# A change to a kernel

A Trainium2 kernel in raw Bass. Each change is traced through the code before it is run; then its result is given, and at the end why.

## The inputs

From the reference program:

~~~python
D_MODEL = 1024
BATCH = 1
SEQ = 512
DEPTH = 1
CTX_LEN = 256
GRID_W = 64
RET_HEADS = 8
RET_DK = 64
RET_DV = 64
QK_WIDTH = RET_HEADS * RET_DK
RET_WIDTH = RET_HEADS * RET_DV
RET_CHUNK = 128
ROPE_PAIRS_PER_AXIS = RET_DK // 4
ROPE_BASE = 10000.0
FNET_GROUPS = 4
FNET_GROUP_DIM = 128
FNET_WIDTH = FNET_GROUPS * FNET_GROUP_DIM
MIX_WIDTH = RET_WIDTH + FNET_WIDTH
Q_OFF = 0
K_OFF = Q_OFF + QK_WIDTH
V_OFF = K_OFF + QK_WIDTH
G_OFF = V_OFF + RET_WIDTH
F_OFF = G_OFF + RET_WIDTH
IN_WIDTH = F_OFF + FNET_WIDTH
PEER_HEADS = 8
PEER_D_KEY = 256
PEER_N_KEYS = 128
PEER_N_EXPERTS = PEER_N_KEYS * PEER_N_KEYS
PEER_TOPK = 16
PEER_BLOCK = 128
N_MOD = 6
EPS = 1e-6
kernel_name = 'hybrid_retention_fnet_peer_dit_layer'
_drawn_inputs = setup_inputs
def setup_inputs(seed: int = 0) -> dict:
    key = jax.random.key(seed)
    ks = jax.random.split(key, 24)
    f32 = jnp.float32
    def nrm(k, shape, scale):
        return jax.random.normal(k, shape, f32) * scale
    def gain(k, shape):
        return 1.0 + 0.05 * jax.random.normal(k, shape, f32)
    base_decay = -(5.0 + jnp.arange(RET_HEADS, dtype=f32)) * np.float32(np.log(2.0))
    return {
        'x': nrm(ks[0], (BATCH, SEQ, D_MODEL), 1.0),
        'c': nrm(ks[1], (BATCH, D_MODEL), 1.0),
        'ctx': nrm(ks[2], (BATCH, CTX_LEN, D_MODEL), 1.0),
        'c_ctx': nrm(ks[3], (D_MODEL,), 1.0),
        'w_ada': nrm(ks[4], (DEPTH, D_MODEL, N_MOD * D_MODEL), 0.5 * D_MODEL ** -0.5),
        'b_ada': nrm(ks[5], (DEPTH, N_MOD * D_MODEL), 0.01),
        'norm_pre_mix': gain(ks[6], (DEPTH, D_MODEL)),
        'norm_post_mix': gain(ks[7], (DEPTH, D_MODEL)),
        'w_in': nrm(ks[8], (DEPTH, D_MODEL, IN_WIDTH), D_MODEL ** -0.5),
        'ret_decay_fwd': base_decay[None, :] + nrm(ks[9], (DEPTH, RET_HEADS), 0.05),
        'ret_decay_bwd': base_decay[None, :] + nrm(ks[10], (DEPTH, RET_HEADS), 0.05),
        'ret_norm_gain': gain(ks[11], (DEPTH, RET_WIDTH)),
        'w_out': nrm(ks[12], (DEPTH, MIX_WIDTH, D_MODEL), MIX_WIDTH ** -0.5),
        'norm_pre_ffn': gain(ks[13], (DEPTH, D_MODEL)),
        'norm_post_ffn': gain(ks[14], (DEPTH, D_MODEL)),
        'peer_w_query': nrm(ks[15], (DEPTH, D_MODEL, PEER_HEADS * PEER_D_KEY), D_MODEL ** -0.5),
        'peer_sub_keys_1': nrm(ks[16], (DEPTH, PEER_N_KEYS, PEER_D_KEY // 2), (PEER_D_KEY // 2) ** -0.5),
        'peer_sub_keys_2': nrm(ks[17], (DEPTH, PEER_N_KEYS, PEER_D_KEY // 2), (PEER_D_KEY // 2) ** -0.5),
        'peer_u': nrm(ks[18], (DEPTH, PEER_N_EXPERTS, D_MODEL), D_MODEL ** -0.5),
        'peer_v': nrm(ks[19], (DEPTH, PEER_N_EXPERTS, D_MODEL), D_MODEL ** -0.5),
    }
def setup_inputs(seed=0):
    import zlib
    import numpy as np
    out = dict(_drawn_inputs(seed))
    spreads = {}
    factors = {'norm_post_ffn': 3.984}
    for name, (base, spread) in spreads.items():
        noise = np.random.default_rng([zlib.crc32(name.encode()), seed]).standard_normal(out[name].shape)
        drawn = base * np.exp(spread * noise) if base else spread * noise
        out[name] = jnp.asarray(drawn.astype(out[name].dtype))
    for name, factor in factors.items():
        out[name] = (out[name] * factor).astype(out[name].dtype)
    return out
~~~

## The kernel

This version passes the check below. Parts that the changes do not touch are left out, as marked.

~~~python
from contextlib import ExitStack
import numpy as np
import concourse.bass as bass
from concourse import mybir
F32 = mybir.dt.float32
F32R = mybir.dt.float32r
U32 = mybir.dt.uint32
F16 = mybir.dt.float16
ALU = mybir.AluOpType
ACT = mybir.ActivationFunctionType
AX = mybir.AxisListType.X
P = 128
D = 1024
KC = D // P
N = 512
TB = N // P
NCTX = 256
CB = NCTX // P
GRID_W = 64
HEADS = 8
DH = 64
PAIRS = HEADS // 2
# ... lines 23 to 55 left out
def build(nc, x, ctxt, cols, w_ada, w_in, w_out, w_q, keys, u_t, v_nat, rope, dft, dft_small, ident_in,
# ... lines 57 to 60 left out
    with es:
# ... lines 62 to 64 left out
        K = 1024
# ... lines 66 to 90 left out
        dec_rows = at("dec_rows", rA + 12 * K, [PAIRS, 2, P])
        ck_w = at("ck_w", rA + 16 * K, [2, CB, W512])
        state = [at("state_fwd", rA + 24 * K, [TB, PAIRS, P]), at("state_bwd", rF, [TB, PAIRS, P])]
# ... lines 94 to 96 left out
        ada_w = [at(f"ada_w{k}", rE + 8 * K * k if k < 4 else rF + 8 * K * (k - 4), [2 * D]) for k in range(KC)]
        mod_rows = at("mod_rows", rI, [2 * D])
# ... lines 99 to 112 left out
        scores = at("scores", rE, [HEADS, N])
# ... lines 114 to 117 left out
        cx = at("cx", rJ + 8 * K, [CB, D])
# ... lines 119 to 129 left out
        cv_sb = at("cv_sb", rG + 8 * K, [CB, W512])
        ck_sb = at("ck_sb", rG + 12 * K, [CB, W512])
        cT_hi = at("cT_hi", rB, [KC, NCTX], F32R)
        cT_lo = at("cT_lo", rB + 8 * K, [KC, NCTX], F32R)
        qT = at("qT", rB, [PAIRS, N])
        kT = at("kT", rB + 8 * K, [PAIRS, N])
        f_hi = at("f_hi", rI, [TB, W512], F32R)
        f_lo = at("f_lo", rI + 8 * K, [TB, W512], F32R)
        ret_hi = at("ret_hi", rI, [PAIRS, N], F32R)
        ret_lo = at("ret_lo", rI + 8 * K, [PAIRS, N], F32R)
        ret_sq = at("ret_sq", rI + 12 * K, [2, N])
        ret_rs = at("ret_rs", rA + 16 * K, [PAIRS, N])
        mix_r = at("mix_r", rF, [PAIRS, N])
# ... lines 143 to 153 left out
        ident = small("ident", [P])
        rope_sb = small("rope_sb", [TB, ROPE_KINDS, 32])
        csil = small("csil", [KC, 2])
# ... lines 157 to 171 left out
        ck_pos = small("ck_pos", [2, CB])
        ck_dec = small("ck_dec", [2, CB, HEADS])
# ... lines 174 to 177 left out
        chunk_dec = small("chunk_dec", [2, PAIRS])
# ... lines 179 to 182 left out
        mask = at("mask", tv_at, [HEADS, P])
# ... lines 184 to 195 left out
        ps = es.enter_context(nc.psum_tensor("ps", [P, 8, 512], F32))
# ... lines 197 to 199 left out
        ada_in = [sem(f"ada_in{k}") for k in range(KC)]
        part_in = [sem(f"part_in{i}") for i in range(PART_RING)]
        raw_in = [sem(f"raw_in{i}") for i in range(RAW)]
        ada_used, split_hi, split_lo, split_used = (
            sem("ada_used"), sem("split_hi"), sem("split_lo"), sem("split_used"))
        iotas, silu_done, lg_step = sem("iotas"), sem("silu_done"), sem("lg_step")
        ada_done, rows_out, modc_done, part_done = sem("ada_done"), sem("rows_out"), sem("modc_done"), sem("part_done")
# ... lines 207 to 216 left out
        dft1_done, y_r, y_l, dft2_done, four_r, four_l = (
            sem("dft1_done"), sem("y_r"), sem("y_l"), sem("dft2_done"), sem("four_r"), sem("four_l"))
        ret_step, ret_act, st_done, st_taken = sem("ret_step"), sem("ret_act"), sem("st_done"), sem("st_taken")
        kw_done, st_scaled, exp_step = sem("kw_done"), sem("st_scaled"), sem("exp_step")
        ckd_done, ckw_done = sem("ckd_done"), sem("ckw_done")
# ... lines 222 to 224 left out
        rsq_done, rsum_done, rms_done, rrt_done, rinv_done, normed, mixr_done, ret_r, ret_l = (
            sem("rsq_done"), sem("rsum_done"), sem("rms_done"), sem("rrt_done"), sem("rinv_done"), sem("normed"),
# ... lines 227 to 274 left out
        def _(sp):
# ... lines 276 to 287 left out
            for kc in range(KC):
                sp.dma_start(ada_w[kc][:], w_ada[kc * P:(kc + 1) * P, 0:2 * D]).then_inc(ada_in[kc], 16)
# ... lines 290 to 378 left out
        def _(pool):
# ... lines 380 to 383 left out
            pool.iota(ck_pos[:, 0, :], [[-P, CB]], base=NCTX - 1, channel_multiplier=-1,
                      allow_small_or_imprecise_dtypes=True).then_inc(iotas, 1)
            pool.iota(ck_pos[:, 1, :], [[P, CB]], base=0, channel_multiplier=1,
# ... lines 387 to 403 left out
            pool.wait_ge(dft1_done, 8)
# ... lines 405 to 421 left out
        def _(act):
# ... lines 423 to 425 left out
            act.dma_start(ident[:], ident_in).then_inc(ident_ld, 16)
# ... lines 427 to 430 left out
            act.activation(csil[:].rearrange("p c t -> p (c t)"), colp[:, C_C:C_BADA], ACT.Silu).then_inc(silu_done, 1)
# ... lines 432 to 443 left out
            squares([(cx[:, tb, :], TB + tb) for tb in range(CB)], None, TB)
            act.wait_ge(ms_done, 1)
            act.activation(rs[:, 0:6], ss[:, 0:6], ACT.Sqrt).then_inc(rt_done, 1)
# ... lines 447 to 452 left out
            act.wait_ge(ada_done, 1)
            act.activation(mod_rows[0:2, 0:D], ps[0:2, 0:2, :].rearrange("p a n -> p (a n)"),
                           ACT.Copy).then_inc(rows_out, 1)
            def round_unit(n):
                s = n
                raw_ready(act, n)
                if s < SPLIT:
                    act.wait_ge(ada_used, s + 1)
                if 20 <= s < 20 + SPLIT:
                    act.wait_ge(*((ret_done, 2), (ret_done, 4), (st_done, 2), (st_done, 2))[s - 20])
                if s >= SPLIT:
                    act.wait_ge(*unit_used(s - SPLIT))
                act.activation(ws_hi[s % SPLIT][:], raw[:, n % RAW, :], ACT.Copy).then_inc(split_hi, 1)
            def take_piece(p):
# ... lines 467 to 472 left out
                for cb in range(CB if p < 2 else 0):
                    src = ps[:, c_banks[p][cb], :]
                    act.activation([ck_sb, cv_sb][p][:, cb, :], src, ACT.Copy,
                                   scale=[DH ** -0.5, 1.0][p]).then_inc(proj_taken, 1)
            for p in range(n_proj):
                for j in range(4):
                    round_unit(4 * p + j)
# ... lines 480 to 502 left out
            round_dft(2)
            round_dft(3)
            act.wait_ge(tail_in, 32)
            act.activation(dfs_hi[:], dfs_raw[:], ACT.Copy).then_inc(dft_r, 1)
            take_piece(n_proj - 1)
            act.wait_ge(ckd_done, 4)
            act.activation(ck_dec[:], ck_dec[:], ACT.Exp).then_inc(ret_act, 1)
            act.activation(chunk_dec[:].rearrange("p d c -> p (d c)"), lg[:, 0:2 * PAIRS], ACT.Exp,
                           scale=float(P)).then_inc(ret_act, 1)
            act.wait_ge(expo_done, HEADS)
            act.activation(mask[:], mask[:], ACT.Exp).then_inc(mask_done, 1)
            def round_y(g):
                for t in range(2):
                    act.wait_ge(dft1_done, 2 * g + t + 1)
                    if g >= 2:
                        act.wait_ge(dft2_done, g - 1)
                    act.activation(y_hi[:, g % 2, t, :], ps[:, 2 * g + t, :], ACT.Copy).then_inc(y_r, 1)
            def round_four(g):
                act.wait_ge(dft2_done, g + 1)
                act.activation(four_hi[:, g, :], ps[:, 2 * g, :], ACT.Copy).then_inc(four_r, 1)
            round_y(0)
            round_y(1)
            round_four(0)
            round_y(2)
            round_four(1)
            round_y(3)
            round_four(2)
            round_four(3)
            if upto < 3:
                return
            def square(c2):
                act.wait_ge(ret_done, c2 + 1)
                if c2 >= 2:
                    act.wait_ge(rsum_done, c2 - 1)
                act.activation(ret_sq[:, c2 % 2, :], ps[:, 2 * c2 + 1, :], ACT.Square).then_inc(rsq_done, 1)
            act.wait_ge(dft1_done, 8)
            act.wait_ge(iotas, 7)
            for c2 in range(PAIRS):
# ... lines 541 to 555 stand in the diff
            round_unit(22)
            round_ret(0)
            round_ret(1)
            round_unit(23)
            round_ret(2)
            round_ret(3)
            if upto < 4:
                return
            for m in range(4):
                round_unit(24 + m)
            act.wait_ge(mixr_done, PAIRS)
            for r in range(2):
                for a in range(2):
                    act.wait_ge(gg_sum, 2 * r + a + 1)
                    act.activation(gg[:, r, a * 512:a * 512 + 512], ps[:, 4 * r + 2 * a + 1, :],
                                   ACT.Copy).then_inc(gg_step, 1)
            def square_y(tb):
                act.wait_ge(y_whole, tb + 1)
                if tb:
                    act.wait_ge(ysq_done, tb)
                act.activation(junk2[:, 0, :], y_banks[:, tb, :], ACT.Square,
                               accum_out=ss[:, tb:tb + 1]).then_inc(ysq_done, 1)
            def root_y(tb):
                act.wait_ge(yms_done, tb + 1)
                act.activation(rs[:, tb:tb + 1], ss[:, tb:tb + 1], ACT.Sqrt).then_inc(yrt_done, 1)
            def square_x(tb):
                act.wait_ge(x2_done[1 - tb // 2], tb % 2 + 1)
                if tb:
                    act.wait_ge(xsq_done, tb)
                act.activation(junk2[:, 1, :], x2[:, tb, :], ACT.Square, accum_out=ss[:, 4 + tb:5 + tb]).then_inc(xsq_done, 1)
            def root_x(tb):
                act.wait_ge(xms_done, tb + 1)
                act.activation(rs[:, 4 + tb:5 + tb], ss[:, 4 + tb:5 + tb], ACT.Sqrt).then_inc(xrt_done, 1)
            for m in range(3):
                round_unit(28 + m)
            for tb in range(TB):
                square_y(tb)
                root_y(tb)
# ... lines 594 to 603 left out
            for m in range(2 * PH):
                if m >= 3:
                    round_unit(28 + m)
# ... lines 607 to 673 left out
            def root(tb):
                act.wait_ge(fms_done, tb + 1)
                act.activation(rs[:, tb:tb + 1], ss[:, tb:tb + 1], ACT.Sqrt).then_inc(frt_done, 1)
# ... lines 677 to 684 left out
        def _(dve):
# ... lines 686 to 696 left out
            lgs(dve.reciprocal(lgt[:, 5, :], lgt[:, 3, :]))
# ... lines 698 to 705 left out
            dve.reciprocal(rs[:, 0:6], rs[:, 0:6]).then_inc(rs_done, 1)
# ... lines 707 to 709 left out
            for tb in range(CB):
                dve.tensor_scalar(cx[:, tb, :], cx[:, tb, :], rs[:, TB + tb:TB + tb + 1], None, ALU.mult).then_inc(xn_done, 1)
            msteps = [0]
            def modulation(bank, bada, gain):
                sh = ps[:, bank, 0:2 * KC].rearrange("p (c t) -> p c t", t=2)
                sc = ps[:, bank, 2 * KC:4 * KC].rearrange("p (c t) -> p c t", t=2)
                dve.tensor_tensor(mod_b[:], sh, colp[:, bada:bada + KC].unsqueeze(2).broadcast_to([P, KC, 2]),
                                  ALU.add).then_inc(mod_step, 1)
                dve.tensor_tensor(mod_t[:], sc, colp[:, bada + KC:bada + 2 * KC].unsqueeze(2).broadcast_to([P, KC, 2]),
# ... lines 719 to 721 left out
                dve.scalar_tensor_tensor(mod_a[:], mod_t[:], 1.0,
                                         colp[:, gain:gain + KC].unsqueeze(2).broadcast_to([P, KC, 2]),
# ... lines 724 to 729 left out
            dve.wait_ge(ada_done, 1)
            dve.tensor_copy(mod_rows[0:2, D:2 * D], ps[0:2, 2:4, :].rearrange("p a n -> p (a n)")).then_inc(rows_out, 1)
# ... lines 732 to 736 left out
            def rest_unit(n):
                dve.wait_ge(split_hi, n + 1)
                dve.tensor_tensor(ws_lo[n % SPLIT][:], raw[:, n % RAW, :], ws_hi[n % SPLIT][:].bitcast(F32),
                                  ALU.subtract).then_inc(split_lo, 1)
# ... lines 741 to 750 left out
            def add_parts(i):
                for u in part_group(i):
                    g, kc = divmod(u, KC)
                    dve.wait_ge(part_in[u % PART_RING], 16 * (u // PART_RING + 1))
                    if kc == 0:
                        dve.tensor_scalar(part_acc[g][:], part_w[u % PART_RING][:], csil[:, kc, 0:1], None,
                                          ALU.mult).then_inc(part_done, 1)
                    else:
                        dve.wait_ge(part_done, u)
                        dve.scalar_tensor_tensor(part_acc[g][:], part_w[u % PART_RING][:], csil[:, kc, 0:1],
                                                 part_acc[g][:], ALU.mult, ALU.add).then_inc(part_done, 1)
            for j in range(4):
                if j == 0:
                    rest_unit(0)
# ... lines 765 to 768 left out
                if j < 3:
                    rest_unit(j + 1)
# ... lines 771 to 773 left out
            def rope_all(t, kind):
                for tb in range(TB):
                    s = tb % 2
                    src = t[:, tb, :].rearrange("p (h a r) -> p h a r", h=HEADS, a=2)
                    one = rope_tmp[:, s, 0, :].rearrange("p (h a r) -> p h a r", h=HEADS, a=2)
                    two = rope_tmp[:, s, 1, :].rearrange("p (h a r) -> p h a r", h=HEADS, a=2)
                    def table(k):
                        return rope_sb[:, tb, kind + k, :].unsqueeze(1).broadcast_to([P, HEADS, 32])
# ... lines 782 to 792 left out
            for p in range(n_proj + 1):
                for j in range(4 if 0 < p < n_proj else 0):
                    rest_unit(4 * p + j)
# ... lines 796 to 817 left out
                if p == 4:
                    dve.wait_ge(proj_taken, 20)
                    rope_all(q_sb, 0)
            if upto < 2:
                return
            for m in range(4):
                dve.wait_ge(dft_r, m + 1)
                dve.tensor_tensor(dft_lo[:, 2 * m:2 * m + 2, :], dft_raw[:, 2 * m:2 * m + 2, :],
                                  dft_hi[:, 2 * m:2 * m + 2, :].bitcast(F32), ALU.subtract).then_inc(dft_l, 1)
            dve.wait_ge(dft_r, 5)
            dve.tensor_tensor(dfs_lo[:], dfs_raw[:], dfs_hi[:].bitcast(F32), ALU.subtract).then_inc(dft_l, 1)
            def rest_y(g):
                for t in range(2):
                    dve.wait_ge(y_r, 2 * g + t + 1)
                    dve.tensor_tensor(y_lo[:, g % 2, t, :], ps[:, 2 * g + t, :], y_hi[:, g % 2, t, :].bitcast(F32),
                                      ALU.subtract).then_inc(y_l, 1)
            def rest_four(g):
                dve.wait_ge(four_r, g + 1)
                dve.tensor_tensor(four_lo[:, g, :], ps[:, 2 * g, :], four_hi[:, g, :].bitcast(F32),
                                  ALU.subtract).then_inc(four_l, 1)
            dve.wait_ge(iotas, 7)
            for d in range(2):
                for jb in range(CB):
                    dve.tensor_scalar(ck_dec[:, d, jb, :], lg[:, 8 + 8 * d:16 + 8 * d], ck_pos[:, d, jb:jb + 1], None,
                                      ALU.mult).then_inc(ckd_done, 1)
            dve.tensor_scalar(r_fwd[:], delta[:], 0.0, None, ALU.max).then_inc(ret_step, 1)
            dve.tensor_scalar(r_bwd[:], delta[:], -1.0, 0.0, ALU.mult, ALU.max).then_inc(ret_step, 1)
            dve.wait_ge(ret_step, 2)
            for h in range(HEADS):
                dve.tensor_scalar(mask[:, h, :], r_bwd[:], lg[:, 16 + h:17 + h], None, ALU.mult).then_inc(exp_step, 1)
            for h in range(HEADS):
                dve.wait_ge(exp_step, h + 1)
                dve.scalar_tensor_tensor(mask[:, h, :], r_fwd[:], lg[:, 8 + h:9 + h], mask[:, h, :], ALU.mult,
                                         ALU.add).then_inc(expo_done, 1)
            def by_heads(t):
                return t.rearrange("p (h e) -> p h e", h=HEADS)
            def weighted_key(d, n):
                c = n if d == 0 else TB - 1 - n
# ... lines 856 to 861 stand in the diff
            weighted_key(0, 0)
            rest_y(1)
            weighted_key(0, 1)
            rest_four(0)
            weighted_key(0, 2)
            rest_y(2)
            weighted_key(1, 0)
            rest_four(1)
# ... lines 870 to 887 stand in the diff
                dve.tensor_tensor(scores[:, h, :].rearrange("p (c n) -> p c n", c=TB),
                                  ps[:, 2 * (h % 3), :].rearrange("p (c n) -> p c n", c=TB),
                                  mask[:, h, :].unsqueeze(1).broadcast_to([P, TB, P]), ALU.mult).then_inc(msc_done, 1)
            def blocks_of(t, a):
                return t[64 * a:64 * a + 64].rearrange("p (c m) -> p c m", c=PAIRS)[:, :, 64 * a:64 * a + 64]
            def scan(d):
                dve.wait_ge(st_done, d + 1)
                dve.wait_ge(iotas, 13)
                dve.wait_ge(ret_act, 2)
                for n in range(TB):
                    new = state[d][:, n, :, :].rearrange("p c m -> p (c m)")
                    if n:
                        dve.wait_ge(st_taken, 2 * (TB * d + n))
                        dve.tensor_tensor(state[d][:, n, :, :], state[d][:, n - 1, :, :],
                                          chunk_dec[:, d, :].unsqueeze(2).broadcast_to([P, PAIRS, P]),
                                          ALU.mult).then_inc(st_scaled, 1)
                        dve.wait_ge(st_scaled, (TB - 1) * d + n)
                    for a in range(2):
                        own = blocks_of(ps[:, 1 + 2 * n, :], a)
                        if n:
                            ins = dve.tensor_tensor(blocks_of(new, a), blocks_of(new, a), own, ALU.add)
                        else:
                            ins = dve.tensor_copy(blocks_of(new, a), own)
                        ins.then_inc(st_taken, 1)
            def mean_square(c2):
                dve.wait_ge(rsum_done, c2 + 1)
                dve.tensor_scalar(ret_rs[:, c2, :], ps[:, 6, :], 1.0 / DH, EPS, ALU.mult, ALU.add).then_inc(rms_done, 1)
            def decayed(c2):
                for d in range(2):
                    dve.wait_ge(dec_done, 2 * c2 + d + 1)
                    if c2 >= 2:
                        dve.wait_ge(ret_done, c2 - 1)
                    dve.tensor_tensor(q_dec[:, c2 % 2, d, :].rearrange("p (c n) -> p c n", c=TB),
# ... lines 921 to 930 stand in the diff
            scan(1)
            masked(5)
            decayed(1)
# ... lines 934 to 950 stand in the diff
                for c2 in pairs:
                    dve.wait_ge(normed, c2 + 1)
                    dve.scalar_tensor_tensor(mix_r[:, c2, :], mix_r[:, c2, :], colp[:, C_RET + c2:C_RET + c2 + 1],
                                             gate[:, c2, :], ALU.mult, ALU.mult).then_inc(mixr_done, 1)
            def norm_rest(pairs):
                for c2 in pairs:
# ... lines 957 to 968 stand in the diff
                                  ident[:].unsqueeze(1).broadcast_to([P, KC, P]),
                                  mod2[:, g, :].unsqueeze(2).broadcast_to([P, KC, P]), ALU.mult).then_inc(diag_done, 1)
            if upto < 4:
                return
            for m in range(4, 8):
                rest_unit(20 + m)
            def mean_y(tb):
                dve.wait_ge(ysq_done, tb + 1)
                dve.tensor_scalar(ss[:, tb:tb + 1], ss[:, tb:tb + 1], 1.0 / D, EPS, ALU.mult, ALU.add).then_inc(yms_done, 1)
            def mean_x(tb):
                dve.wait_ge(xsq_done, tb + 1)
                dve.tensor_scalar(ss[:, 4 + tb:5 + tb], ss[:, 4 + tb:5 + tb], 1.0 / D, EPS, ALU.mult,
                                  ALU.add).then_inc(xms_done, 1)
                dve.wait_ge(xrt_done, tb + 1)
                dve.reciprocal(rs[:, 4 + tb:5 + tb], rs[:, 4 + tb:5 + tb]).then_inc(xrs_done, 1)
            for m in range(3):
                rest_unit(28 + m)
            dve.wait_ge(x_again, 16)
            dve.wait_ge(gg_step, 4)
            mean_y(0)
            for tb in range(TB):
                if tb + 1 < TB - 1:
                    mean_y(tb + 1)
                dve.wait_ge(yrt_done, tb + 1)
                dve.reciprocal(rs[:, tb:tb + 1], rs[:, tb:tb + 1]).then_inc(yrs_done, 1)
                dve.wait_ge(yrs_done, tb + 1)
                dve.scalar_tensor_tensor(out_tmp[:, tb, :], y_banks[:, tb, :], rs[:, tb:tb + 1], gg[:, 0, :], ALU.mult,
                                         ALU.mult).then_inc(y_scaled, 1)
                if tb >= 2:
                    dve.wait_ge(y_scaled, tb + 1)
                    dve.tensor_tensor(x2[:, tb, :], x2[:, tb, :], out_tmp[:, tb, :], ALU.add).then_inc(x2_done[0], 1)
                if tb == TB - 2:
                    mean_y(TB - 1)
            for tb in range(TB):
                mean_x(tb)
                dve.wait_ge(xrs_done, tb + 1)
                dve.tensor_scalar(xn2[:, tb, :], x2[:, tb, :], rs[:, 4 + tb:5 + tb], None, ALU.mult).then_inc(xn_done, 1)
# ... lines 1006 to 1018 left out
            for m in range(2 * PH):
                if m >= 3:
                    rest_unit(28 + m)
# ... lines 1022 to 1029 left out
            with dve.Fori(0, TB) as tb:
# ... lines 1031 to 1052 left out
                step(dve.tensor_tensor(cand[:], tv[:, 0, :, :].unsqueeze(3).broadcast_to([P, PH, TOPK, TOPK]),
                                       tv[:, 1, :, :].unsqueeze(2).broadcast_to([P, PH, TOPK, TOPK]), ALU.add))
# ... lines 1055 to 1062 left out
                for half in range(2):
                    step(dve.tensor_tensor(eq[:].rearrange("p h k a -> p (h k) a"),
                                           cpf[:, half, :].unsqueeze(2).broadcast_to([P, PICKS, TOPK]),
                                           iota_k[:].unsqueeze(1).broadcast_to([P, PICKS, TOPK]), ALU.is_equal))
                    step(dve.tensor_tensor(eq[:], eq[:], tif[:, half, :, :].unsqueeze(2).broadcast_to([P, PH, TOPK, TOPK]),
# ... lines 1068 to 1070 left out
                step(dve.tensor_tensor(picks[:, 2, bass.ds(tb, 1), :].rearrange("p a (h k) -> p (a h) k", h=PH), best,
                                       sm[:, 0:PH].unsqueeze(2).broadcast_to([P, PH, TOPK]), ALU.subtract))
# ... lines 1073 to 1077 left out
            dve.reciprocal(sm[:], sm[:]).then_inc(soft_step, 1)
            dve.wait_ge(soft_step, 2)
            pw = picks[:, 2, :, :].rearrange("p b (h k) -> p (b h) k", h=PH)
            dve.tensor_tensor(pw, pw, sm[:].unsqueeze(2).broadcast_to([P, TB * PH, TOPK]), ALU.mult).then_inc(soft_step, 1)
# ... lines 1082 to 1112 left out
                if k == 0:
                    dve.wait_ge(grp_in[buf], group_use)
                if not first:
                    dve.wait_ge(coef_l, b + (-1))
                dve.tensor_tensor(coef[:, p, :].rearrange("p (a t) -> p a t", t=CHUNK),
                                  grp_g[:, buf, k, :].rearrange("p (a t) -> p a t", t=CHUNK),
                                  grp_w[:, buf, :, k, :], ALU.mult).then_inc(coef_done, 1)
            def rests(b, p):
                dve.wait_ge(v_hi, b + 1)
                dve.tensor_tensor(ws_lo[p][:], blk_raw[:, p, :], ws_hi[p][:].bitcast(F32), ALU.subtract).then_inc(v_lo, 1)
                dve.wait_ge(coef_r, b + 1)
                dve.tensor_tensor(coef_lo[:, p, :], coef[:, p, :], coef_hi[:, p, :].bitcast(F32),
                                  ALU.subtract).then_inc(coef_l, 1)
            def groups(o, first):
                for buf in range(BUFS):
                    for k in range(GRP):
                        n = buf * GRP + k
                        b = GRP * BUFS * o + n
                        coefficients(b, 32 * GRP * o + 32 * GRP, buf, k, first and n < 2)
                        rests(b, k % 2)
            dve.wait_ge(w_mm, PART_B)
            groups(0, True)
            with dve.Fori(1, EB // (GRP * BUFS)) as o:
                groups(o, False)
            for tb in range(TB):
                dve.wait_ge(fsq_done, tb + 1)
                dve.tensor_scalar(ss[:, tb:tb + 1], ss[:, tb:tb + 1], 1.0 / D, EPS, ALU.mult, ALU.add).then_inc(fms_done, 1)
                dve.wait_ge(frt_done, tb + 1)
                dve.reciprocal(rs[:, tb:tb + 1], rs[:, tb:tb + 1]).then_inc(frs_done, 1)
                dve.wait_ge(frs_done, tb + 1)
                dve.scalar_tensor_tensor(fin[:, tb, :], ps[:, 2 * tb:2 * tb + 2, :].rearrange("p a n -> p (a n)"),
                                         rs[:, tb:tb + 1], gg[:, 1, :], ALU.mult, ALU.mult).then_inc(f_scaled, 1)
                if tb % 2:
                    dve.wait_ge(f_scaled, tb + 1)
                    dve.tensor_tensor(fin[:, tb, :], fin[:, tb, :], x2[:, tb, :], ALU.add).then_inc(fin_done[0], 1)
        @block.tensor
        def _(pe):
            def split_mm(o, lh, ll, rh, rl, start, stop):
# ... lines 1151 to 1162 stand in the diff
                        pe.wait_ge(ct_taken if m % 2 else xt_taken, kc - 1)
                    for tb in range(CB if m % 2 else TB):
                        src = (cx if m % 2 else xs)[:, tb, kc * P:(kc + 1) * P]
                        last = pe.transpose(ps[:, 4 + m % 4, tb * P:(tb + 1) * P], src, ident[:])
                    last.then_inc(tr_done, 1)
            pe.wait_ge(silu_done, 1)
            for kc in range(4):
                ada_chunk(kc)
            pe.wait_ge(ident_ld, 16)
            pe.wait_ge(xn_done, 6)
            for kc in range(4):
                transposed(kc)
            ada_chunk(4)
# ... lines 1176 to 1191 stand in the diff
                lo = ws_lo[s % SPLIT][:].rearrange("p (c n) -> p c n", c=2)
                return hi, lo
            if upto < 1:
                return
            def transpose_pair(m):
                if m >= 4:
                    pe.wait_ge(qk_taken, m - 3)
                for tb in range(TB):
                    src = (k_sb if m < 4 else q_sb)[:, tb, (m % 4) * P:(m % 4 + 1) * P]
                    last = pe.transpose(ps[:, m % 4, tb * P:(tb + 1) * P], src, ident[:])
                last.then_inc(qk_tr, 1)
            def sum_parts():
                pe.wait_ge(part_done, parts)
                pe.wait_ge(iotas, 8)
                pe.wait_ge(proj_taken, 16)
                pe.wait_ge(f_rest, TB)
                for g in range(4):
                    for c in range(KC):
                        last = pe.matmul(ps[:, 4, g * KC + c:g * KC + c + 1], part_acc[g][:, c * P:(c + 1) * P],
                                         ones[:, 0:1], start=True, stop=True)
                last.then_inc(mod2_sum, 1)
            for p in range(n_proj):
                for j in range(4):
                    s = 4 * p + j
                    pe.wait_ge(split_lo, s + 1)
                    if p == 0:
                        pe.wait_ge(full_lo, 4 * j + 4)
                    if p == 3 and j == 3:
                        sum_parts()
                    if p == 4 and j == 2:
                        pe.wait_ge(rope_step, 5 * TB)
                        pe.wait_ge(proj_taken, 20)
                        for m in range(4):
                            transpose_pair(m)
                    hi, lo = unit_k(s)
                    rows_of = [(hT_hi, hT_lo, tb, x_banks[p][tb]) for tb in range(TB)]
                    rows_of += [(cT_hi, cT_lo, cb, c_banks[p][cb]) for cb in range(len(c_banks[p]))]
                    for r, (th, tl, tb, bank) in enumerate(rows_of):
# ... lines 1230 to 1248 left out
            def dft1(g):
                for t in range(2):
# ... lines 1251 to 1260 left out
                    last.then_inc(dft1_done, 1)
# ... lines 1262 to 1278 left out
            def states(d):
                pe.wait_ge(ckw_done, 4)
                pe.wait_ge(kw_done, (TB - 1) * (d + 1))
                if d:
                    pe.wait_ge(st_taken, 2 * TB)
                for c2 in range(PAIRS):
                    col = slice(c2 * P, (c2 + 1) * P)
                    for jb in range(CB):
                        pe.matmul(ps[:, 1, col], ck_w[:, d, jb, col], cv_sb[:, jb, col], start=jb == 0,
                                  stop=jb == CB - 1)
                for n in range(TB - 1):
                    for c2 in range(PAIRS):
                        col = slice(c2 * P, (c2 + 1) * P)
                        last = pe.matmul(ps[:, 3 + 2 * n, col], k_w[:, d, n, col],
                                         v_sb[:, n if d == 0 else TB - 1 - n, col], start=True, stop=True)
                last.then_inc(st_done, 1)
            def score(h):
                r = slice(64 * (h % 2), 64 * (h % 2) + 64)
                if h >= 3:
                    pe.wait_ge(msc_done, h - 2)
                for c in range(TB):
                    tok = slice(c * P, (c + 1) * P)
                    last = pe.matmul(ps[:, 2 * (h % 3), tok], kT[r, h // 2, tok], qT[r, h // 2, tok], start=True,
                                     stop=True)
                last.then_inc(sc_done, 1)
            def outputs(c2):
                bank = ps[:, 2 * c2 + 1, :]
                pe.wait_ge(qd_done, 2 * c2 + 2)
                pe.wait_ge(st_taken, 4 * TB)
                for d in range(2):
                    for c in range(TB):
                        tok = slice(c * P, (c + 1) * P)
                        pe.matmul(bank[:, tok], state[d][:, c if d == 0 else TB - 1 - c, c2, :],
                                  q_dec[:, c2 % 2, d, tok], start=d == 0 and c == 0, stop=False,
                                  skip_group_check=True)
                pe.wait_ge(msc_done, 2 * c2 + 2)
                for h in (2 * c2, 2 * c2 + 1):
                    a = h % 2
                    for c in range(TB):
                        tok = slice(c * P, (c + 1) * P)
                        last = pe.matmul(ps[64 * a:64 * a + 64, 2 * c2 + 1, tok], v_sb[:, c, h * DH:(h + 1) * DH],
                                         scores[:, h, tok], start=False, stop=True, skip_group_check=True)
                last.then_inc(ret_done, 1)
            def sum_squares(c2):
                pe.wait_ge(rsq_done, c2 + 1)
                if c2:
                    pe.wait_ge(rms_done, c2)
# ... lines 1326 to 1334 stand in the diff
            score(5)
# ... lines 1336 to 1347 stand in the diff
                if half == 1:
                    pe.wait_ge(diag_done, 2)
                    for r in range(2):
                        for a in range(2):
                            pe.matmul(ps[:, 4 * r + 2 * a + 1, :], ones[:], diag[:, r, a * 512:a * 512 + 512],
                                      start=True, stop=True).then_inc(gg_sum, 1)
                for n, j in enumerate(OUT_ORDER):
                    s = 20 + 4 * half + n
                    pe.wait_ge(split_lo, s + 1)
                    if half == 0 and n == 0:
                        pe.wait_ge(rms_done, PAIRS)
                    if half == 0 and j < 2:
                        pe.wait_ge(ret_l, 2 * j + 2)
                    if half == 1 and n == 0:
                        pe.wait_ge(gg_step, 4)
                    hi, lo = unit_k(s)
                    for tb in range(TB):
                        for kk in range(2):
                            kc = 2 * j + kk
                            mh, ml = (ret_hi, ret_lo) if kc < 4 else (four_hi, four_lo)
                            last = split_mm(ps[:, 2 * tb + half, :], mh[:, kc % 4, tb * P:(tb + 1) * P],
                                            ml[:, kc % 4, tb * P:(tb + 1) * P], hi[:, kk, :], lo[:, kk, :],
                                            n == 0 and kk == 0, n == 3 and kk == 1)
                        if half == 1 and n == 3:
                            last.then_inc(y_whole, 1)
                    if half == 0 or n < 3:
                        last.then_inc(split_used, 1)
            pe.wait_ge(xn_done, 10)
            for m in range(KC):
                if m >= 6:
                    pe.wait_ge(full_done, 2 * KC + m - 5)
                for tb in range(TB):
                    last = pe.transpose(ps[:, 1 + m % 6, tb * P:(tb + 1) * P], xn2[:, tb, m * P:(m + 1) * P], ident[:])
                last.then_inc(tr_done, 1)
            def key_scores(m):
                pe.wait_ge(q_taken, m + 1)
                if m >= 2:
                    pe.wait_ge(s_taken, m - 1)
# ... lines 1386 to 1437 left out
            for r in range(3):
                for tb in range(TB):
                    last = pe.transpose(ps[:, 2 + r, tb * P:(tb + 1) * P], picks[:, r, tb, :], ident[:])
# ... lines 1441 to 1486 left out
def tables():
# ... lines 1488 to 1490 left out
    pairs = DH // 4
    freqs = (np.float32(10000.0) ** (-np.arange(pairs, dtype=np.float32) / np.float32(pairs))).astype(np.float32)
    ang = np.concatenate([row_ids[:, None] * freqs, col_ids[:, None] * freqs], axis=-1).astype(np.float32)
    cos, sin = np.cos(ang).astype(np.float32), np.sin(ang).astype(np.float32)
    s = np.float32(DH ** -0.5)
# ... lines 1496 to 1504 left out
    return rope, np.ascontiguousarray(big.astype(f)), np.ascontiguousarray(small.astype(f)), np.eye(P, dtype=f)
def layout(x, c, ctx, c_ctx, w_ada, b_ada, norm_pre_mix, norm_post_mix, w_in, ret_decay_fwd, ret_decay_bwd,
# ... lines 1507 to 1512 left out
    dec_pairs = np.repeat(dec.reshape(2, PAIRS, 2).transpose(2, 0, 1).reshape(2, 2 * PAIRS), DH, axis=0)
    dec_heads = np.broadcast_to(dec.reshape(1, 2 * HEADS), (P, 2 * HEADS))
    cols = np.concatenate([cc, col(b_ada[0], 6 * KC), col(norm_pre_mix[0], KC), col(norm_pre_ffn[0], KC),
                           col(norm_post_mix[0], KC), col(norm_post_ffn[0], KC), col(ret_norm_gain[0], PAIRS), dec_pairs,
# ... lines 1517 to 1519 left out
    rope, dft, dft_small, ident = tables()
    return {"x": np.asarray(x)[0], "ctxt": np.asarray(ctx)[0], "cols": cols, "w_ada": np.asarray(w_ada)[0],
            "w_in": np.asarray(w_in)[0], "w_out": np.asarray(w_out)[0],
            "w_q": np.asarray(peer_w_query)[0], "keys": keys, "u_t": u_t, "v_nat": np.asarray(peer_v)[0],
            "rope": rope, "dft": dft, "dft_small": dft_small, "ident_in": ident}
# ... lines 1525 to 1539 left out
~~~

## The check

Each version is built for the chip and then run in the instruction-level simulator with its race detector on. The run must end, and the outputs must be finite and agree with the reference within bounds. A version can fail by a data race, a semaphore race, a deadlock, NaN or inf, wrong values, a read of memory that it has not written, or a refusal by the build. The simulator fills memory that was never written with NaN and refuses most reads of bytes that still belong to an earlier tile.

## Change 1, to the kernel above

~~~diff
--- before.py
+++ after.py
@@ -541,15 +541,19 @@
                 for d in range(2):
                     act.activation(dec_rows[:, c2, d, :], pos_rows[:, d, :], ACT.Exp,
                                    scale=lg[:, d * PAIRS + c2:d * PAIRS + c2 + 1]).then_inc(dec_done, 1)
+            def root_ret(c2):
+                act.wait_ge(rms_done, c2 + 1)
+                act.activation(ret_rs[:, c2, :], ret_rs[:, c2, :], ACT.Sqrt).then_inc(rrt_done, 1)
             square(0)
+            root_ret(0)
             square(1)
+            root_ret(1)
+            round_unit(20)
             square(2)
-            round_unit(20)
+            root_ret(2)
             square(3)
             round_unit(21)
-            for c2 in range(PAIRS):
-                act.wait_ge(rms_done, c2 + 1)
-                act.activation(ret_rs[:, c2, :], ret_rs[:, c2, :], ACT.Sqrt).then_inc(rrt_done, 1)
+            root_ret(3)
             def round_ret(c2):
                 act.wait_ge(mixr_done, c2 + 1)
                 act.activation(ret_hi[:, c2, :], mix_r[:, c2, :], ACT.Copy).then_inc(ret_r, 1)
@@ -856,6 +860,11 @@
                 dve.tensor_tensor(by_heads(k_w[:, d, n, :]), by_heads(k_sb[:, c, :]),
                                   ck_dec[:, d, 1 - d, :].unsqueeze(2).broadcast_to([P, HEADS, DH]),
                                   ALU.mult).then_inc(kw_done, 1)
+            def weighted_context(d):
+                for jb in range(CB):
+                    dve.tensor_tensor(by_heads(ck_w[:, d, jb, :]), by_heads(ck_sb[:, jb, :]),
+                                      ck_dec[:, d, jb, :].unsqueeze(2).broadcast_to([P, HEADS, DH]),
+                                      ALU.mult).then_inc(ckw_done, 1)
             dve.wait_ge(split_used, 4 * n_proj)
             dve.wait_ge(ret_act, 1)
             rest_y(0)
@@ -870,18 +879,13 @@
             weighted_key(1, 1)
             rest_y(3)
             weighted_key(1, 2)
+            dve.wait_ge(dft1_done, 8)
+            weighted_context(0)
             rest_four(2)
+            weighted_context(1)
             rest_four(3)
             if upto < 3:
                 return
-            dve.wait_ge(dft1_done, 8)
-            dve.wait_ge(ret_act, 1)
-            for d in range(2):
-                for jb in range(CB):
-                    dve.tensor_tensor(ck_w[:, d, jb, :].rearrange("p (h e) -> p h e", h=HEADS),
-                                      ck_sb[:, jb, :].rearrange("p (h e) -> p h e", h=HEADS),
-                                      ck_dec[:, d, jb, :].unsqueeze(2).broadcast_to([P, HEADS, DH]),
-                                      ALU.mult).then_inc(ckw_done, 1)
             def masked(h):
                 dve.wait_ge(mask_done, 1)
                 dve.wait_ge(sc_done, h + 1)
@@ -921,10 +925,10 @@
                                       qT[:, c2, :].rearrange("p (c n) -> p c n", c=TB),
                                       dec_rows[:, c2, d, :].unsqueeze(1).broadcast_to([P, TB, P]),
                                       ALU.mult).then_inc(qd_done, 1)
+            scan(0)
             masked(0)
             masked(1)
             masked(2)
-            scan(0)
             masked(3)
             masked(4)
             decayed(0)
@@ -934,17 +938,7 @@
             masked(6)
             masked(7)
             decayed(2)
-            decayed(3)
-            mean_square(0)
-            mean_square(1)
-            mean_square(2)
-            rest_unit(20)
-            mean_square(3)
-            rest_unit(21)
             def norm(pairs):
-                for c2 in pairs:
-                    dve.wait_ge(rrt_done, c2 + 1)
-                    dve.reciprocal(ret_rs[:, c2, :], ret_rs[:, c2, :]).then_inc(rinv_done, 1)
                 for c2 in pairs:
                     dve.wait_ge(rinv_done, c2 + 1)
                     dve.tensor_tensor(mix_r[:, c2, :], ps[:, 2 * c2 + 1, :], ret_rs[:, c2, :], ALU.mult).then_inc(normed, 1)
@@ -957,12 +951,26 @@
                     dve.wait_ge(ret_r, c2 + 1)
                     dve.tensor_tensor(ret_lo[:, c2, :], mix_r[:, c2, :], ret_hi[:, c2, :].bitcast(F32),
                                       ALU.subtract).then_inc(ret_l, 1)
+            def inverse(c2):
+                dve.wait_ge(rrt_done, c2 + 1)
+                dve.reciprocal(ret_rs[:, c2, :], ret_rs[:, c2, :]).then_inc(rinv_done, 1)
+            mean_square(0)
+            decayed(3)
+            inverse(0)
+            rest_unit(20)
+            mean_square(1)
+            inverse(1)
+            mean_square(2)
+            mean_square(3)
+            rest_unit(21)
             norm((0, 1))
+            inverse(2)
+            norm_rest((0, 1))
             rest_unit(22)
-            norm_rest((0, 1))
+            inverse(3)
             norm((2, 3))
+            norm_rest((2, 3))
             rest_unit(23)
-            norm_rest((2, 3))
             dve.wait_ge(mod2_step, 4)
             for r, g in enumerate((0, 3)):
                 dve.tensor_tensor(diag[:, r, :].rearrange("p (c n) -> p c n", c=KC),
@@ -1151,12 +1159,12 @@
                 pe.matmul(o, lh, rh, start=start, stop=False, skip_group_check=True)
                 pe.matmul(o, lh, rl, start=False, stop=False, skip_group_check=True)
                 return pe.matmul(o, ll, rh, start=False, stop=stop, skip_group_check=True)
-            def ada_chunk(kc):
+            def ada_chunk(kc, signal=ada_used):
                 pe.wait_ge(ada_in[kc], 16)
                 for n in range(4):
                     last = pe.matmul(ps[0:2, n, :], csil[:, kc, :], ada_w[kc][:, n * 512:(n + 1) * 512],
-                                     start=kc == 0, stop=kc == KC - 1)
-                last.then_inc(ada_used, 1)
+                                     start=kc == 0, stop=kc == KC - 2)
+                last.then_inc(signal, 1)
             def transposed(kc):
                 for m in (2 * kc, 2 * kc + 1):
                     if m >= 4:
@@ -1176,16 +1184,16 @@
             ada_chunk(5)
             for kc in range(4, KC):
                 transposed(kc)
-            ada_chunk(6)
-            pe.wait_ge(ada_in[KC - 1], 16)
-            for n in range(4):
-                last = pe.matmul(ps[0:2, n, :], csil[:, KC - 1, :], ada_w[KC - 1][:, n * 512:(n + 1) * 512],
-                                 start=False, stop=True)
-            last.then_inc(ada_done, 1)
+            ada_chunk(6, ada_done)
             pe.wait_ge(rows_out, 2)
             pe.wait_ge(xt_taken, KC - 1)
             for ch in range(2 * KC):
-                last = pe.transpose(ps[:, 4, 2 * ch:2 * ch + 2], mod_rows[0:2, ch * P:(ch + 1) * P], ident[0:2, 0:2])
+                pe.matmul(ps[:, 4, 2 * ch:2 * ch + 2], mod_rows[0:2, ch * P:(ch + 1) * P], ident[0:2, 0:2],
+                          start=ch == 0, stop=False, skip_group_check=True)
+            pe.wait_ge(ada_in[KC - 1], 16)
+            for ch in range(2 * KC):
+                last = pe.matmul(ps[:, 4, 2 * ch:2 * ch + 2], ada_w[KC - 1][:, ch * P:(ch + 1) * P],
+                                 csil[:, KC - 1, :], start=False, stop=True, skip_group_check=True)
             last.then_inc(modc_done, 1)
             def unit_k(s):
                 hi = ws_hi[s % SPLIT][:].rearrange("p (c n) -> p c n", c=2)
@@ -1326,9 +1334,9 @@
                 pe.matmul(ps[:, 6, :], blocks[:], ret_sq[:, c2 % 2, :], start=True, stop=True).then_inc(rsum_done, 1)
             pe.wait_ge(iotas, 11)
             pe.wait_ge(four_l, 4)
+            states(0)
             for h in range(3):
                 score(h)
-            states(0)
             score(3)
             score(4)
             states(1)
@@ -1336,12 +1344,13 @@
             outputs(0)
             score(6)
             score(7)
+            sum_squares(0)
             outputs(1)
             outputs(2)
-            sum_squares(0)
+            sum_squares(1)
             outputs(3)
-            for c2 in range(1, PAIRS):
-                sum_squares(c2)
+            sum_squares(2)
+            sum_squares(3)
             if upto < 4:
                 return
             for half in range(2):
~~~

### Trace

1. Inventory in diff order.
- ACT: new `root_ret(c2)` (waits `rms_done`, roots `ret_rs`, raises `rrt_done`). Roots interleave with `square` and `round_unit(20)`/`(21)`.
- DVE: `weighted_context(d)` defined (`ck_sb`, `ck_dec` to `ck_w`, `ckw_done`). It is called around `rest_four(2)` behind `dft1_done` 8, and the old loop is removed.
- DVE: `scan(0)` moves before `masked(0)`.
- DVE: the tail with `decayed(3)`, `mean_square`, `rest_unit` and reciprocals is split out and reordered through `inverse(c2)`.
- PE: `ada_chunk` takes a signal and stops at `KC - 2`. Chunk 6 raises `ada_done`, and chunk 7 goes straight into bank 4 columns on top of identity matmuls of `mod_rows`.
- PE: `states(0)` precedes the scores; the `sum_squares` calls interleave with `outputs`.

2. Modulation values. Chunks 0..6 accumulate in banks 0..3, with start at kc 0 and stop at kc 6. `mod_rows` therefore holds seven of eight partial sums. For each ch, `mod_rows[0:2, ch*P:...]` with `ident[0:2, 0:2]` gives a [128, 2] transposed copy. Then `ada_w[7][:, ch*P:...]` as stationary and `csil[:, 7, :]` as moving give sum over k of w[k, p]·csil[k, t], also [128, 2]. The sum is the full projection.

3. Does `start=ch == 0` alone accumulate properly in bank 4? By the Trainium skill's PSUM page, the first flagged matmul clears the written bits over the whole bank and quadrants. Columns 2..31 then find clear bits and overwrite, and the second loop finds them set and adds. Both operands are SBUF and the output is 128 partitions of PSUM. The values hold.

4. `ada_used` now reaches 6, not 7, and `ada_done` still reaches 1. The printed waiter is `act.wait_ge(ada_used, s + 1)` for `s < SPLIT`. The four-entry tuple indexed by `s - 20` over `20 <= s < 20 + SPLIT` implies SPLIT at most 4, so that wait needs at most 4. Later reuse of `ada_w[7]` at rF + 24K by a queue that looked only at `ada_done` would lie in omitted lines, so nothing is concluded there.

5. `weighted_context`. The waits of the removed block were `dft1_done` 8 and `ret_act` 1. The first is placed just before `weighted_context(0)`, the second stands before `rest_y(0)`. Can `dft1_done` 8 block here? The preceding `rest_y(3)` waits for `y_r` 8, and ACT's last `round_y(3)` unit itself waited for `dft1_done` 8, so it is already met. `ckw_done` still totals 4.

6. `states(0)` first, then `scan(0)`. PE waits `ckw_done` 4 and `kw_done` 3, both issued by DVE before `scan(0)`. States write banks 1, 3, 5, 7; scores write 0, 2, 4. `scan(0)` waits `st_done` 1, raised before any score. `score(3)` waits `msc_done` 1 from `masked(0)`, which follows `scan(0)` and waits only `mask_done` and `sc_done` 1. `states(1)` waits `st_taken` 8, the full output of `scan(0)` (4 blocks times 2). That part moves.

7. PE interleave. `outputs(0)` needs `qd_done` 2, `st_taken` 16 and `msc_done` 2, all from DVE instructions up to `scan(1)` and before. Score 6 and 7 need `msc_done` 4 and 5. `sum_squares(0)` writes bank 6, whose `four` data was consumed by `four_l` 4, and waits `rsq_done` 1 from `square(0)`, which waits `ret_done` 1. So `rsum_done` reaches 1. `outputs(1)` needs `qd_done` 4 from `decayed(1)`, so `ret_done` reaches 2.

8. ACT order after the change, from the diff: `square(0)`, `root_ret(0)`, `square(1)`, `root_ret(1)`, `round_unit(20)`, `square(2)`, `root_ret(2)`, `square(3)`, `round_unit(21)`, `root_ret(3)`. DVE order: `decayed(2)`, `mean_square(0)`, `decayed(3)`, `inverse(0)`, `rest_unit(20)`, `mean_square(1)`, `inverse(1)`, `mean_square(2)`, `mean_square(3)`, `rest_unit(21)`.

9. First trip. DVE `mean_square(0)` passes on `rsum_done` 1 and raises `rms_done` to 1. ACT `root_ret(0)` waits `rms_done, 1` and raises `rrt_done` to 1. `decayed(3)` waits `ret_done` 2, met in step 7. `inverse(0)` waits `rrt_done` 1, met.

10. Second trip. ACT `square(1)` runs on `ret_done` 2 and raises `rsq_done` to 2. `root_ret(1)` then executes `act.wait_ge(rms_done, c2 + 1)`, value 2. DVE is at `rest_unit(20)`, which executes `dve.wait_ge(split_hi, n + 1)`, value 21. Who can raise each?
- `split_hi` rises once per `round_unit`. The projection loop gives units 0..19: PE gives the output projection unit numbers `20 + 4 * half + n`, right after the projection units. The 21st increment is `round_unit(20)`, and it stands behind `root_ret(1)` on ACT.
- `rms_done` rises only in `mean_square`; the second increment is `mean_square(1)`, behind `rest_unit(20)` on DVE.

11. Could an omitted `round_unit` have supplied `split_hi` 21 in advance? The hunk shows unit 20 issued exactly once, here, and the removed line `round_unit(20)` is its former place. Unit 20 cannot be taken earlier without a `round_unit(20)` call ahead of `root_ret(1)`. Could ACT pass its own wait through queue reordering? ScalarE and VectorE queues are strict FIFO in the Trainium skill's TensorE page, and each wait precedes the later instruction in its stream. The cycle is closed: ACT needs `mean_square(1)`, DVE needs `round_unit(20)`.

12. PE does not relieve it. `sum_squares(1)` can complete and raise `rsum_done` to 2, yet DVE does not get to use it. PE proceeds to `outputs(3)` (`qd_done` 8 is met) and stops at `sum_squares(2)`, which needs `rsq_done` 3 from `square(2)`, behind the stuck ACT.

13. The old order had `square(0)`, `square(1)`, `square(2)`, `round_unit(20)` with no root before it, and `mean_square(0..2)` before `rest_unit(20)`, so neither side depended on the other in a circle.

14. Remaining places. `ret_rs` (rA + 16K) overlays `ck_w`, last read by `states(1)`, which precedes `sum_squares(0)` and hence `mean_square(0)`. `mix_r` overlays `state_bwd`; `norm((0, 1))` follows `mean_square(3)`, so `outputs(3)` is over. `norm_rest((0, 1))` before `rest_unit(22)` is safe: ACT issues unit 22 and then `round_ret(0)`, and neither waits for `rest_unit(22)`. No further fault appears there.

15. Weighing. The arithmetic of the modulation change and the moved scans holds on the printed lines. The circle between `root_ret(1)`/`round_unit(20)` on ACT and `rest_unit(20)`/`mean_square(1)` on DVE is met on every schedule. The run is forecast to stop with ACT at `rms_done` 2 and DVE at `split_hi` 21.

Verdict before the run: it deadlocks (chance of passing: 2 in 100).

### Result

The version deadlocked.

~~~text
DeadlockException: Deadlock detected!
simulate(): machine quiescent with 20 timeline(s) still parked — deadlock:
  core 0 I-1234: parked on SemWait { wait: SyncWait { sync_type: semaphore, id: 198, ant_name: Some("y_scaled"), wait_mode: sem_ge_imm, wait_value: Some(1), wait_reg: None }, receive_overhead_ns: 35 }
  core 0 I-1500: parked on SemWait { wait: SyncWait { sync_type: semaphore, id: 183, ant_name: Some("rms_done"), wait_mode: sem_ge_imm, wait_value: Some(2), wait_reg: None }, receive_overhead_ns: 8 }
  core 0 I-2670: parked on SemWait { wait: SyncWait { sync_type: semaphore, id: 125, ant_name: Some("split_hi"), wait_mode: sem_ge_imm, wait_value: Some(21), wait_reg: None }, receive_overhead_ns: 7 }
[cut]
~~~

## Trying a fix

Step 10 found this fault: `rms_done` at value 2 is ACT's wait in `root_ret(1)`, and `split_hi` at 21 is DVE's wait in `rest_unit(20)`. The `y_scaled` line, wait value 1, belongs to a later consumer, likely an omitted queue. The message is cut.

~~~diff
--- before.py
+++ after.py
@@ -958,7 +958,7 @@
             decayed(3)
             inverse(0)
-            rest_unit(20)
             mean_square(1)
             inverse(1)
+            rest_unit(20)
             mean_square(2)
             mean_square(3)
~~~

`mean_square(1)` needs only `sum_squares(1)`, so `root_ret(1)` passes, ACT reaches `round_unit(20)`, and `rest_unit(20)` follows. Units 21 to 23 stand in compatible orders: `root_ret(3)` needs `mean_square(3)`, which precedes `rest_unit(21)`. PE needs `split_lo` 21 only after `sum_squares(3)`. No count changes. The remaining risk is a hidden fault behind the stop, such as reuse of buffers in omitted lines, or wrong values from the modulation change; both look unlikely. Chance of passing: 88 in 100.

The patched version passed the check.

The run confirms that the circle is gone and that no second fault stood behind it in the simulator; the patched version was not run on a chip. The patch cures the fault and keeps every part of the change except one position: `rest_unit(20)` now stands behind `mean_square(1)` and `inverse(1)`. Directly after `mean_square(1)`, ahead of `inverse(1)`, would also break the circle.

## Why change 1 failed

The rule comes from the code: an increment must be reachable without passing a wait that depends on it. Before the change no root stood between the squares and `round_unit(20)`, and three mean squares preceded `rest_unit(20)`, so each engine could reach its increment first. The Trainium skill's TensorE page calls the ScalarE and VectorE queues strict FIFO, so a chip should hang as well (not run).

The trace in hindsight. Steps 10 and 11 decided it, and they hold. The count of twenty earlier units rests partly on the left-out value of `n_proj`; the run, parked at `split_hi` 21, shows that no left-out line supplied the missing increment. The patched version keeps the modulation accumulation, the moved `scan(0)` and the moved `weighted_context`, so the doubts that steps 3, 5 and 6 closed stay closed in the simulator. Step 4's possible later reuse of `ada_w[7]` raised no failure there.

To carry over. When stages are interleaved on in-order engines that wait on each other, list the queues side by side and follow each wait to the increment that meets it, and on through the waits that stand before that increment. No such chain may come back to an increment that stands behind the wait it started from.
